# A change to a kernel

A Trainium2 kernel in Tile. Each change is traced through the code before it is run; then its result is given, and at the end why.

## The inputs

From the reference program:

~~~python
D_MODEL = 1024
BATCH = 1
SEQ = 512
DEPTH = 1
A_HEADS = 8
A_HEAD_DIM = 64
A_WIDTH = A_HEADS * A_HEAD_DIM
MOBA_BLOCK = 256
MOBA_TOPK = 3
MOBA_QCHUNK = 32
ROPE_THETA = 10000.0
B_HEADS = 4
B_HEAD_DIM = 128
B_WIDTH = B_HEADS * B_HEAD_DIM
MLSTM_CHUNK = 64
CONV_WIDTH = 4
D_FF = ((8 * D_MODEL + 3 * 256 - 1) // (3 * 256)) * 256
NORM_EPS = 1e-6
IN_SIZES = [A_WIDTH, A_WIDTH, A_WIDTH,
            2 * B_WIDTH,
            B_WIDTH, B_WIDTH,
            B_HEADS, B_HEADS,
            D_MODEL, D_MODEL]
IN_WIDTH = sum(IN_SIZES)
IN_SPLITS = [int(s) for s in np.cumsum(IN_SIZES)[:-1]]
CHUNK = 64
QBLK = 128
A_QBLK = CHUNK
HEAD_DIM = 64
A_DIM = A_HEADS * HEAD_DIM
IDX_HEADS = 8
IDX_DIM = 64
TOPK_MAX = 256
B_HEADS_2 = 8
B_DIM = B_HEADS_2 * HEAD_DIM
C_HEADS = 4
C_HEAD_DIM = 128
C_DIM = C_HEADS * C_HEAD_DIM
N_MEM = 256
N_BRANCH = 3
D_FF_2 = ((8 * D_MODEL // 3 + 255) // 256) * 256
REL_BUCKETS = 32
REL_MAX_DIST = 128
EPS = 1e-6
N_IN = sum(SPLIT_SIZES)
def setup_inputs(seed=0):
    out = dict(first_inputs(seed))
    for name, value in second_inputs(seed + 1).items():
        if name != "x":
            out[name + "_2"] = value
    return out
def setup_inputs(seed=0):
    import zlib
    import numpy as np
    out = dict(_drawn_inputs(seed))
    spreads = {}
    factors = {'b_igate': 64.0,
     'mlstm_norm_g': 3.429,
     'b_gate_2': 8.0,
     'g_mem_2': 8.0,
     'g_mix_post_2': 3.449,
     'g_ffn_pre_2': 3.342,
     'g_ffn_post_2': 16.196,
     'rel_bias_2': 4.226}
    for name, (base, spread) in spreads.items():
        noise = np.random.default_rng([zlib.crc32(name.encode()), seed]).standard_normal(out[name].shape)
        drawn = base * np.exp(spread * noise) if base else spread * noise
        out[name] = __import__('jax').numpy.asarray(drawn.astype(out[name].dtype))
    for name, factor in factors.items():
        out[name] = (out[name] * factor).astype(out[name].dtype)
    return out
~~~

## The kernel

This version passes the check below. Parts that the changes do not touch are left out, as marked.

~~~python
import math
from contextlib import ExitStack
import numpy as np
import concourse.bass as bass
import concourse.tile as tile
from concourse import mybir
F32 = mybir.dt.float32
F32R = mybir.dt.float32r
BF16 = mybir.dt.bfloat16
AF = mybir.ActivationFunctionType
ALU = mybir.AluOpType
AX = mybir.AxisListType
PSUM = bass.MemoryType.PSUM
DRAM = bass.MemoryType.DRAM
P = 128
S = 512
D = 1024
KD = D // P
NT = S // P
DFF = 2816
FF_PARTS = (8, 7, 7)
EPS = 1e-6
NEG = -1.0e30
SENT = -3.0e38
INADM = -2.0e38
VEC_ORDER = (("norm_mix_g", 8), ("norm_ffn_g", 8), ("norm_final_g", 8), ("mlstm_norm_g", 4),
             ("conv_w", 32), ("g_mix_pre_2", 8), ("b_gate_2", 24), ("g_mem_2", 8),
             ("g_mix_post_2", 8), ("g_ffn_pre_2", 8), ("g_ffn_post_2", 8))
VOFF, _o = {}, 0
for _n, _w in VEC_ORDER:
    VOFF[_n] = _o
    _o += _w
NVEC = _o
def weight_plan():
    plan = []
    def fm(name, mat, cols, r0=0, kt=8):
        n = len(cols) // P
        L = kt * P
        step = 2 if kt == 4 else 1
        for i in range(0, n, step):
            blocks = [(r0, kt, cols[j * P:(j + 1) * P]) for j in range(i, min(i + step, n))]
            plan.append((name, mat, L, blocks))
    def tm(name, mat, cols):
        w = len(cols) // 2
        for c in range(2):
            cc = cols[c * w:(c + 1) * w]
            for r0 in (0, 512):
                plan.append((name, mat, 4 * w, [(r0, 4, cc)]))
    def rg(a, n):
        return list(range(a, a + n))
    def ffn(name, up, down):
        f0 = 0
        for np_ in FF_PARTS:
            cols = []
            for j in range(f0, f0 + np_):
                cols += rg(j * P, P) + rg(DFF + j * P, P)
            fm(name + "_up", up, cols)
            fm(name + "_dn", down, rg(0, D), r0=f0 * P, kt=np_)
            f0 += np_
    w = "w_in"
    tm("va", w, rg(1024, 512))
    for c in range(4):
        fm("ka", w, rg(512 + P * c, P))
        fm("qa", w, rg(P * c, P))
    fm("qkb", w, rg(1536, 1024))
    tm("vb", w, rg(2560, 256) + rg(3584, 4) + rg(2816, 256) + rg(3588, 4))
    fm("ob", w, rg(3072, 512))
    for g in range(2):
        fm("ga", w, rg(3592 + 512 * g, 512))
        fm("pa", "w_proj_a", rg(512 * g, 512), kt=4)
    for g in range(2):
        fm("gb", w, rg(4616 + 512 * g, 512))
        fm("pb", "w_proj_b", rg(512 * g, 512), kt=4)
    fm("wo", "w_out", rg(0, D))
    ffn("f1", "w_gate_up", "w_down")
    m = "w_mem_kv_2"
    fm("mk", m, rg(0, 512))
    tm("mv", m, rg(512, 512))
    w = "w_in_2"
    fm("iq", w, rg(1536, 512) + rg(2048, 64) + rg(2048, 64))
    tm("av", w, rg(1024, 512) + rg(2112, 8))
    fm("cq", w, rg(3656, 512))
    fm("bk", w, rg(2632, 512))
    fm("bq", w, rg(2120, 512))
    tm("bv", w, rg(3144, 512))
    for g in range(2):
        fm("gc", w, rg(4168 + 2048 + 512 * g, 512))
        fm("uc", "w_up_c_2", rg(512 * g, 512), kt=4)
    for c in range(4):
        fm("ak", w, rg(512 + P * c, P))
        fm("aq", w, rg(P * c, P))
    for g in range(2):
        fm("gb2", w, rg(4168 + 1024 + 512 * g, 512))
        fm("ub", "w_up_b_2", rg(512 * g, 512), kt=4)
    for g in range(2):
        fm("ga2", w, rg(4168 + 512 * g, 512))
        fm("ua", "w_up_a_2", rg(512 * g, 512), kt=4)
    fm("wo2", "w_out_2", rg(0, D))
    ffn("f2", "w_ffn_in_2", "w_ffn_out_2")
    return plan
USE = {}
POOLSQ = "01111111"
MOBA_C = 0
DSA_C = 0
CUT = 4
TOKEN_MAJOR = ("va", "vb", "mv", "av", "bv")
LNEXP = "natural_log_exp_and_others"
EXPTANH = "exp_and_others"
class Build:
    def __init__(self, tc, ctx, ins, out):
        self.tc, self.nc, self.ins, self.out = tc, tc.nc, ins, out
        self.table = None
        self.sb = ctx.enter_context(tc.tile_pool(name="sb", bufs=1))
        self.ps = ctx.enter_context(tc.tile_pool(name="ps", bufs=1, space=PSUM))
        self.dr = ctx.enter_context(tc.tile_pool(name="dr", bufs=1, space=DRAM))
        self.cnt = 0
        self.hooks = []
        self.hold = 0.0
        self.later = []
        self.evq = []
        self.active = []
    def load_table(self, name, *after):
        with ExitStack() as order:
            for i in after:
                order.enter_context(self.tc.issue_after(i))
            self.table = self.nc.scalar.preload_act_table_set(name).ins
    def load_lnexp(self, *after):
        self.load_table(LNEXP, *after)
    def act(self, out, in_, func, **kw):
        if func in (AF.Exp, AF.Ln, AF.Tanh):
            with self.tc.issue_after(self.table):
                r = self.nc.scalar.activation(out, in_, func, **kw)
            self.last_exp = r.ins
            return r
        return self.nc.scalar.activation(out, in_, func, **kw)
    def act_group(self, calls, func):
        with self.tc.issue_after(self.last_exp):
            for out, in_, kw in calls:
                r = self.nc.scalar.activation(out, in_, func, **kw)
        self.load_lnexp(r.ins)
        self.hold = 1.1
    def t(self, tag, shape, dt=F32, bufs=1):
        self.cnt += 1
        n = 1
        for d in shape[1:]:
            n *= d
        n *= 2 if dt == BF16 else 4
        o = USE.get(tag, (0, 0))
        USE[tag] = (max(o[0], n), max(o[1], bufs))
        return self.sb.tile(shape, dt, tag=tag, name=f"{tag}_{self.cnt}", bufs=bufs)
    def bank(self, tag, bufs):
        self.cnt += 1
        return self.ps.tile([P, 512], F32, tag=tag, name=f"p{tag}_{self.cnt}", bufs=bufs)
    def bk_d(self):
        return self.bank("d", 3)
    def bk_s(self):
        return self.bank("s", 3)
    def bk_t(self):
        return self.bank("t", 1)
    def bk_o(self):
        return self.bank("o", 1)
    def tmp(self, shape=None, dt=F32):
        return self.t("tmp", shape or [P, S], dt, bufs=4)
    def sm(self, w):
        return self.t("small", [P, w], F32, bufs=24)
    def start(self, gen, rate=1):
        self.active.append([gen, rate, 0.0])
    def pump(self, amount=1.0):
        if self.hold > 0.0:
            self.hold -= amount
            return
        for a in list(self.active):
            a[2] += a[1] * amount
            while a[2] >= 1.0:
                a[2] -= 1.0
                try:
                    next(a[0])
                except StopIteration:
                    self.active.remove(a)
                    break
    def finish(self, gen):
        for a in list(self.active):
            if a[0] is gen:
                for _ in gen:
                    pass
                self.active.remove(a)
    def init_weights(self):
        self.halves = []
        off = 0
        self.chunks = []
        for ci, (name, mat, L, blocks) in enumerate(weight_plan()):
            H = len(blocks)
            self.chunks.append((off, H, L))
            for j, (r0, kt, cols) in enumerate(blocks):
                self.halves.append((name, ci, j, L, kt, len(cols)))
            off += P * H * L
        self.raw = {}
        self.split = {}
        self.wi = 0
        self.next_dma = 0
        self.next_split = 0
    def emit_dma(self):
        ci = self.next_dma
        if ci >= len(self.chunks):
            return
        off, H, L = self.chunks[ci]
        r = self.t("raw", [P, H * L], F32, bufs=2)
        src = self.ins["wts"][off:off + P * H * L].rearrange("(p f) -> p f", p=P)
        for w in self.pieces(ci, H * L):
            self.nc.sync.dma_start(r[:, w], src[:, w])
        self.raw[ci] = r
        self.next_dma += 1
    @staticmethod
    def pieces(ci, n):
        m = n // (4 if ci < 1 else 2 if ci < 2 else 1)
        return [slice(a, a + m) for a in range(0, n, m)]
    def emit_split(self):
        i = self.next_split
        if i >= len(self.halves):
            return
        name, ci, j, L, kt, w = self.halves[i]
        while self.next_dma <= min(ci + 1, len(self.chunks) - 1):
            self.emit_dma()
        parts = []
        n = (kt + CUT - 1) // CUT
        for k0 in range(0, kt, n):
            m = min(n, kt - k0) * w
            hi = self.t("whi", [P, m], F32R, bufs=2 * CUT)
            lo = self.t("wlo", [P, m], F32R, bufs=2 * CUT)
            r = self.raw[ci][:, j * L + k0 * w:j * L + k0 * w + m]
            self.nc.scalar.copy(hi, r)
            self.nc.vector.tensor_sub(lo, r, hi.bitcast(F32))
            parts += [(hi[:, a:a + w], lo[:, a:a + w]) for a in range(0, m, w)]
        self.split[i] = parts
        self.next_split += 1
    def next_half(self, expect):
        i = self.wi
        name, ci, j, L, kt, w = self.halves[i]
        assert name == expect, (name, expect)
        ahead = 0 if expect in TOKEN_MAJOR else 1
        while self.next_split <= i + ahead and self.next_split < len(self.halves):
            self.emit_split()
        self.wi += 1
        return self.split.pop(i)
    def done_tile(self, evac):
        self.evq.append(evac)
        if self.hooks:
            self.hooks.pop(0)()
        if not self.hooks:
            while self.evq:
                self.evq.pop(0)()
        for e in self.later:
            e[0] -= 1
        while self.later and self.later[0][0] <= 0:
            self.later.pop(0)[1]()
    def fm(self, name, rhs_hi, rhs_lo, evac, N=S, k0=0):
        ws = self.next_half(name)
        ps = self.bk_d()
        mm = self.nc.tensor.matmul
        for k, (hi, lo) in enumerate(ws):
            xh, xl = rhs_hi(k0 + k), rhs_lo(k0 + k)
            mm(ps[:, :N], hi, xh, start=(k == 0), stop=False)
            mm(ps[:, :N], hi, xl, start=False, stop=False)
            mm(ps[:, :N], lo, xh, start=False, stop=(k == len(ws) - 1))
            self.pump(N / 4096.0)
        self.done_tile(lambda: evac(ps))
    def tmaj(self, name, xh, xl, ntok, evac):
        mm = self.nc.tensor.matmul
        for c in range(2):
            ws = [self.next_half(name) for _ in range(2)]
            w = ws[0][0][0].shape[1]
            for t0 in range(0, ntok, 2):
                pss = [self.bk_d() for _ in range(2)]
                for kh in range(2):
                    for i in range(2):
                        for k, (hi, lo) in enumerate(ws[kh]):
                            kk = kh * 4 + k
                            st = kh == 0 and k == 0
                            en = kh == 1 and k == 3
                            sl = slice((t0 + i) * P, (t0 + i + 1) * P)
                            mm(pss[i][:, :w], xh[:, kk, sl], hi, start=st, stop=False)
                            mm(pss[i][:, :w], xh[:, kk, sl], lo, start=False, stop=False)
                            mm(pss[i][:, :w], xl[:, kk, sl], hi, start=False, stop=en)
                            self.pump(1 / 16.0)
                    if t0 + 2 >= ntok:
                        self.emit_split()
                for i in range(2):
                    self.done_tile((lambda ps, tk: lambda: evac(c, tk, ps, w))(pss[i], t0 + i))
    def split_to(self, hi, lo, src, g=None):
        nc = self.nc
        if g is None:
            nc.scalar.copy(hi, src)
            nc.vector.tensor_sub(lo, src, hi.bitcast(F32))
        else:
            self.act(hi, src, AF.Copy, scale=g)
            nc.vector.scalar_tensor_tensor(lo, src, g, hi.bitcast(F32), op0=ALU.mult,
                                           op1=ALU.subtract)
    def pair_tiles(self, *tags):
        ts = [self.quad(tag) if tag in ("G", "Y") else self.t(tag, [P, 4, S], F32R) for tag in tags]
        return lambda h: ts[h // 4][h % 4] if isinstance(ts[h // 4], list) else ts[h // 4][:, h % 4, :]
    def quad(self, tag, dt=F32R, shape=None):
        return [self.t(tag, shape or [P, S], dt, bufs=4) for _ in range(4)]
    def stack_heads(self, dst, c, src):
        nc = self.nc
        for h, a, b in ((2 * c, slice(0, 64), slice(64, 128)), (2 * c + 1, slice(64, 128), slice(0, 64))):
            d = dst(h)
            nc.scalar.copy(d[a, :], src[a, :])
            nc.vector.tensor_sub(d[b, :], src[a, :], d[a, :].bitcast(F32))
    def twin_heads(self, hi, lo, c, src):
        nc = self.nc
        for h, a, b in ((2 * c, slice(0, 64), slice(64, 128)), (2 * c + 1, slice(64, 128), slice(0, 64))):
            d, e = hi(h), lo(h)
            nc.scalar.copy(d[a, :], src[a, :])
            nc.vector.tensor_sub(e[a, :], src[a, :], d[a, :].bitcast(F32))
            for x in (d, e):
                nc.sync.dma_start(x[b, :].bitcast(F32), x[a, :].bitcast(F32))
    def qk(self, out, q, khi, klo):
        mm = self.nc.tensor.matmul
        mm(out, q, khi, start=True, stop=False)
        mm(out, q, klo, start=False, stop=True)
    def vec(self, name, k):
        o = VOFF[name] + k
        return self.vecs[:, o:o + 1]
    def sq_add(self, acc, src, first, g=1.0, eng=None):
        nc = self.nc
        if first:
            self.act(acc, src, AF.Square, scale=g)
        else:
            q = self.tmp()[:, :acc.shape[1]]
            self.act(q, src, AF.Square, scale=g)
            (eng or nc.vector).tensor_add(acc, acc, q)
    def rsqrt_small(self, out, ms, w):
        nc = self.nc
        y, a, b, c = self.sm(w), self.sm(w), self.sm(w), self.sm(w)
        self.act(a, ms, AF.Ln)
        self.act(y, a, AF.Exp, scale=-0.5)
        nc.vector.tensor_mul(b, y, y)
        nc.vector.scalar_tensor_tensor(c, b, -0.5, ms, op0=ALU.mult, op1=ALU.mult)
        nc.vector.scalar_tensor_tensor(out, c, 1.5, y, op0=ALU.add, op1=ALU.mult)
    def bcast_rows(self, ps, cols, n=NT):
        for j in range(n):
            self.nc.tensor.matmul(ps[:, j * P:(j + 1) * P], cols(j).to_broadcast([P, P]),
                                  self.ident, start=True, stop=True)
    def stat_hooks(self, acc, tag, ntok=NT, copy=True):
        accs = acc if isinstance(acc, list) else [acc]
        nc = self.nc
        res = {}
        def cols():
            ps = self.bk_t()
            for j in range(ntok):
                for i, a in enumerate(accs):
                    nc.tensor.matmul(ps[:, j:j + 1], a[:, j * P:(j + 1) * P], self.ones[:, 0:1],
                                     start=(i == 0), stop=(i == len(accs) - 1))
            ms = self.sm(ntok)
            nc.vector.tensor_scalar(ms, ps[:, :ntok], 1.0 / D, EPS, op0=ALU.mult, op1=ALU.add)
            r = self.t("rc_" + tag, [P, NT], F32, bufs=2)
            self.rsqrt_small(r[:, :ntok], ms, ntok)
            res["c"] = r
        def rows():
            ps = self.bk_t()
            r = res["c"]
            self.bcast_rows(ps, lambda j: r[:, j:j + 1], ntok)
            if not copy:
                res["R"] = ps
                return
            R = self.t("R", [P, S], F32, bufs=2)
            nc.scalar.copy(R[:, :ntok * P], ps[:, :ntok * P])
            res["R"] = R
        return res, [cols, rows]
    def prologue(self):
        nc, ins = self.nc, self.ins
        self.load_lnexp()
        self.x = self.t("H16", [P, KD, S])
        self.vecs = self.t("vecs", [P, NVEC])
        nc.sync.dma_start(self.vecs, ins["vecs"])
        nc.sync.dma_start(self.x[:, 0:1, :], ins["xT"][:, 0:1, :])
        self.init_weights()
        self.emit_dma()
        for k in range(1, KD):
            nc.sync.dma_start(self.x[:, k, :], ins["xT"][:, k, :])
            if k == 3:
                self.emit_dma()
        cst = self.t("cst", [P, 5 * P])
        nc.sync.dma_start(cst, ins["cst"])
        self.ident, self.tri, self.ntri, self.causal, self.chm = [
            cst[:, i * P:(i + 1) * P] for i in range(5)]
        self.bif = self.t("bif", [P, 8])
        nc.sync.dma_start(self.bif, ins["bif"].to_broadcast([P, 8]))
        self.ones = self.t("ones", [P, P])
        nc.vector.memset(self.ones, 1.0)
        self.nones = self.t("nones", [P, P], F32R)
        nc.vector.tensor_scalar(self.nones, self.ones, -1.0, None, op0=ALU.mult)
        self.ntrir = self.t("ntrir", [P, P], F32R)
        nc.vector.tensor_copy(self.ntrir, self.ntri)
        self.identb = self.t("identb", [P, P], BF16)
        nc.vector.tensor_copy(self.identb, self.ident)
        self.strictb = self.t("strictb", [P, P], BF16)
        nc.vector.tensor_scalar(self.strictb, self.ntri, -NEG, None, op0=ALU.mult)
        self.zb = self.t("zb", [P, P], BF16)
        nc.vector.memset(self.zb, 0.0)
        self.zcol = self.t("zcol", [P, 1])
        nc.vector.memset(self.zcol, 0.0)
        self.half_bias = self.t("hb", [P, 24])
        o = VOFF["b_gate_2"]
        nc.vector.tensor_scalar(self.half_bias, self.vecs[:, o:o + 24], 0.5, None, op0=ALU.mult)
        self.gfg = self.t("gfg", [P, 8])
        o, o2 = VOFF["norm_final_g"], VOFF["g_mix_pre_2"]
        nc.vector.tensor_mul(self.gfg, self.vecs[:, o:o + 8], self.vecs[:, o2:o2 + 8])
        self.rope_t = []
        for i in range(2):
            c = self.t("T", [P, S], F32, bufs=2)
            nc.sync.dma_start(c, ins["rope"][:, i * S:(i + 1) * S])
            self.rope_t.append(c)
    def bias_table(self):
        nc, ins = self.nc, self.ins
        rb = self.t("rb", [32, 8])
        nc.sync.dma_start(rb, ins["rel_bias_2"])
        tab = self.dr.tile([8, 640], F32, tag="tab", name="tab", bufs=1)
        self.tabd = self.dr.tile([8, P, 640], F32, tag="tabd", name="tabd", bufs=1)
        for a, n in ((0, 512), (512, 128)):
            oh = self.t("PT", [32, 512], F32, bufs=4)
            nc.sync.dma_start(oh[:, 0:n], ins["onehot"][:, a:a + n])
            ps = self.bk_s()
            nc.tensor.matmul(ps[0:8, :n], rb, oh[:, 0:n], start=True, stop=True)
            tb = self.t("PT", [8, 512], F32, bufs=4)
            nc.scalar.copy(tb[:, 0:n], ps[0:8, :n])
            nc.sync.dma_start(tab[:, a:a + n], tb[:, 0:n])
        for h in range(8):
            nc.sync.dma_start(self.tabd[h], tab[h:h + 1, :].to_broadcast([P, 640]))
    def new_u(self):
        uh = self.t("uh", [P, KD, S], F32R)
        ul = self.t("ul", [P, KD, S], F32R)
        return uh, ul
    @staticmethod
    def acc_k(t):
        return lambda k: t[:, k, :]
    def gated(self, gname, uname, bias, u, R, y, merged, first, before_up=None, last=None, tanh=False):
        nc = self.nc
        uh, ul = u
        G = {}
        def ev_gate(ps, j):
            gt = G[j] = merged[:, j, :] if first else self.t("G", [P, S], F32, bufs=4)
            nc.vector.tensor_mul(gt, ps, R)
            if tanh:
                self.act(gt, gt, AF.Tanh, bias=self.half_bias[:, bias(j):bias(j) + 1], scale=0.5)
            elif j % 4 == 3:
                self.act_group([(G[i], G[i], {} if bias is None else {"bias": self.vec("b_gate_2", bias(i))})
                                for i in range(j - 3, j + 1)], AF.Sigmoid)
# ... lines 449 to 471 left out
    def merged_parts(self):
        return self.pair_tiles("Ba", "Bb"), self.pair_tiles("Ca", "Cb")
    def softmax_finish(self, Pt, sums, N):
        nc = self.nc
        r = self.sm(1)
        nc.vector.reciprocal(r, sums)
        nc.vector.tensor_scalar(Pt[:, :N], Pt[:, :N], r, None, op0=ALU.mult)
    def transpose_p(self, Pt, qt):
        nc = self.nc
        n = qt + 1
        ps = self.bk_t()
        for kt in range(n):
            nc.tensor.transpose(ps[:, kt * P:(kt + 1) * P], Pt[:, kt * P:(kt + 1) * P], self.ident)
        PT = self.t("PT", [P, S], F32, bufs=4)
        nc.scalar.copy(PT[:, :n * P], ps[:, :n * P])
        return PT
    def pv_pair(self, o, v, c, qt, PTs):
        nc = self.nc
        for kt in range(qt + 1):
            for hh in range(2):
                h = 2 * c + hh
                nc.tensor.matmul(o[64 * hh:64 * hh + 64, qt * P:(qt + 1) * P],
                                 v[:, kt, h * 64:(h + 1) * 64], PTs[hh][:, kt * P:(kt + 1) * P],
                                 start=(kt == 0), stop=(kt == qt))
    def pipeline(self, units, stages, ready=None):
        n = len(units)
        for step in range(n + len(stages) - 1):
            while ready is not None and step < n and units[step]["c"] not in ready:
                yield
            for i in range(len(stages)):
                u = step - i
                if 0 <= u < n:
                    stages[i](units[u])
            yield
    def moba(self, q, khi, klo, va, y, ready):
# ... lines 507 to 515 left out
        def s0(u):
            c, qt, h = u["c"], u["qt"], 2 * u["c"] + u["hh"]
            N = P * (qt + 1)
            s = u["s"] = self.bk_s()
            W = max(N, 256)
# ... lines 521 to 541 left out
        def s1(u):
            qt = u["qt"]
            N = P * (qt + 1)
            s = u["s"]
            Pt = u["P"] = self.t("P", [P, S], F32, bufs=5)
            sm = u["sum"] = self.sm(2)
            if qt < 2:
                self.act(Pt[:, :N], s[:, :N], AF.Exp, bias=u["nb"], scale=sc, accum_out=sm[:, 0:1])
            else:
                self.act(Pt[:, :256], s[:, :256], AF.Exp, bias=u["nb0"], scale=sc, accum_out=sm[:, 0:1])
                self.act(Pt[:, 256:N], s[:, 256:N], AF.Exp, bias=u["nb"], scale=sc, accum_out=sm[:, 1:2])
        def s2(u):
            qt = u["qt"]
            sm = u["sum"]
            if qt >= 2:
                t = self.sm(1)
                nc.vector.tensor_add(t, sm[:, 0:1], sm[:, 1:2])
            else:
                t = sm[:, 0:1]
            self.softmax_finish(u["P"], t, P * (qt + 1))
        def s3(u):
            pts[u["hh"]] = u["PT"] = self.transpose_p(u["P"], u["qt"])
        def s4(u):
            c, qt = u["c"], u["qt"]
            if u["hh"] == 0:
                u["peer"] = None
                return
            if qt == 0:
                o[c] = self.bk_o()
            prev = units[units.index(u) - 1]
            self.pv_pair(o[c], va, c, qt, [prev["PT"], u["PT"]])
            if qt == 3:
                self.split_to(y[0][:, c, :], y[1][:, c, :], o[c])
        yield from self.pipeline(units, [s0, s1, s2, lambda u: None, s3, s4], ready)
    def mlstm(self, qb, kb, vb, gif, num, st):
# ... lines 577 to 588 left out
        ps = self.bk_s()
# ... lines 590 to 593 left out
        F = st["F"] = self.t("mF", [P, NT, 4])
# ... lines 595 to 604 left out
        def rows(h):
            crow = self.bk_t()
            self.bcast_rows(crow, lambda j: cc[:, j, h:h + 1])
            M = Ms[h] = self.t("A", [P, S], F32, bufs=2)
            nc.vector.tensor_tensor_scan(M, crow, self.zcol.to_broadcast([P, S]), 0.0, ALU.max, ALU.max)
            for j in range(NT):
                q = self.tmp()
                nc.vector.tensor_tensor_reduce(q[:, :P], M[:, j * P:(j + 1) * P], self.ident, 1.0, 0.0,
                                               ALU.mult, ALU.max, Mc[:, j, h:h + 1])
        units = [dict(h=h, j=j) for h in range(4) for j in range(NT)]
        def s0(u):
            h, j = u["h"], u["j"]
            if j == 0 and h < 3:
                rows(h + 1)
            N = S - P * j
            W = u["W"] = self.t("P", [P, S], F32, bufs=5)
            self.act(W[:, :N], Ms[h][:, j * P:], AF.Exp, bias=cc[:, j, h:h + 1], scale=-1.0)
            nc.gpsimd.affine_select(W[:, :P], W[:, :P], pattern=[[1, P]], compare_op=ALU.is_ge, fill=0.0,
                                    base=0, channel_multiplier=-1)
            s = u["s"] = self.bk_s()
            nc.tensor.matmul(s[:, :N], kb[:, h, j * P:(j + 1) * P], qb[:, h, j * P:], start=True, stop=True)
        def s1(u):
            N = S - P * u["j"]
            sc = u["sc"] = self.t("PT", [P, S], F32, bufs=4)
            nc.vector.scalar_tensor_tensor(sc[:, :N], u["s"][:, :N], dsc, u["W"][:, :N], op0=ALU.mult, op1=ALU.mult)
        def s2(u):
# ... lines 631 to 635 left out
            W = P + 1
# ... lines 637 to 646 left out
        def s3(u):
            h = u["h"]
            if u["j"] == 3:
                q = self.tmp()
                for t in range(NT):
                    self.act(q[:, t * P:(t + 1) * P], num[h][:, t, :], AF.Square, accum_out=msq[:, t, h:h + 1])
# ... lines 653 to 693 left out
    def index_scores(self, iq, ikh, ikl, iw, score):
        nc = self.nc
        units = [dict(qt=qt, h=h) for qt in (1, 2, 3) for h in range(8)]
        def s0(u):
            qt, h = u["qt"], u["h"]
            N = P * (qt + 1)
            s = u["s"] = self.bk_s()
            self.qk(s[:, :N], iq(h)[:, qt * P:(qt + 1) * P], ikh[:, :N], ikl[:, :N])
        def s1(u):
            N = P * (u["qt"] + 1)
            r = u["r"] = self.t("P", [P, S], F32, bufs=5)
            self.act(r[:, :N], u["s"][:, :N], AF.Relu, scale=0.125)
        def s2(u):
            qt, h = u["qt"], u["h"]
            N = P * (qt + 1)
            sc = score[qt]
            w = iw[:, qt, h:h + 1]
            if h == 0:
                nc.vector.tensor_scalar(sc, u["r"][:, :N], w, None, op0=ALU.mult)
            else:
                nc.vector.scalar_tensor_tensor(sc, u["r"][:, :N], w, sc, op0=ALU.mult, op1=ALU.add)
            if h == 7:
                nc.vector.memset(sc[0:64, N - 64:N], INADM)
        yield from self.pipeline(units, [s0, s1, s2])
    def topk(self, score, mask):
        nc = self.nc
        for qt in (1, 2, 3):
            sc = score[qt]
            for r in range(16):
                m8 = self.t("m8", [P, 8], F32, bufs=2)
                nc.vector.max(m8, sc)
                nc.vector.match_replace(sc, m8, sc, SENT)
                yield
            nc.vector.tensor_scalar(sc, sc, SENT, 1.0, op0=ALU.is_equal, op1=ALU.subtract)
            nc.vector.tensor_scalar(mask[qt], sc, -NEG, None, op0=ALU.mult)
            yield
    def dsa(self, aq, akh, akl, av, mask, y, ready):
# ... lines 731 to 733 left out
        def load_T(h):
            T[h] = self.t("T", [P, S], F32, bufs=2)
            src = bass.AP(tensor=self.tabd.tensor, offset=self.tabd.offset + h * P * 640 + 127,
                          ap=[[639, P], [1, S]])
            nc.sync.dma_start(T[h], src)
        def s0(u):
            c, qt, h = u["c"], u["qt"], 2 * u["c"] + u["hh"]
            N = P * (qt + 1)
# ... lines 742 to 744 left out
            W = max(N, 256)
            self.qk(s[:, :W], aq(h)[:, qt * P:(qt + 1) * P], akh(h)[:, :W], akl(h)[:, :W])
            L = u["P"] = self.t("P", [P, S], F32, bufs=5)
# ... lines 748 to 754 left out
        def s1(u):
            N = P * (u["qt"] + 1)
            sm = u["sum"] = self.sm(1)
            self.act(u["P"][:, :N], u["P"][:, :N], AF.Exp, bias=u["nb"], accum_out=sm)
        def s2(u):
            self.softmax_finish(u["P"], u["sum"], P * (u["qt"] + 1))
        def s3(u):
            u["PT"] = self.transpose_p(u["P"], u["qt"])
        def s4(u):
            c, qt = u["c"], u["qt"]
            if u["hh"] == 0:
                return
            if qt == 0:
                o[c] = self.bk_o()
            prev = units[units.index(u) - 1]
            self.pv_pair(o[c], av, c, qt, [prev["PT"], u["PT"]])
            if qt == 3:
                y.append(self.t("Y", [P, S], F32, bufs=4))
                nc.scalar.copy(y[c], o[c])
        yield from self.pipeline(units, [s0, s1, s2, s3, s4], ready)
    def stick(self, bk, bqh, bql, bv, y):
# ... lines 776 to 778 left out
        def s0(u):
            c, kt, h = u["c"], u["kt"], 2 * u["c"] + u["hh"]
            N = S - P * kt
            W = max(N, 256)
# ... lines 783 to 792 left out
            if kt < 3:
                hi = u["hi"] = self.t("P", [P, S], F32R, bufs=5)
                lo = u["lo"] = self.t("P", [P, S], F32R, bufs=5)
                self.split_to(hi[:, :N], lo[:, :N], a)
        def s1(u):
            c, kt, h = u["c"], u["kt"], 2 * u["c"] + u["hh"]
            N = S - P * kt
# ... lines 800 to 802 left out
            else:
                for part in (u["hi"], u["lo"]):
                    nc.tensor.matmul(z[:, :N], self.ntrir, part[:, :N], start=False, stop=True,
                                     skip_group_check=True)
# ... lines 807 to 817 left out
        def s2(u):
# ... lines 819 to 826 left out
            N = S - P * kt
# ... lines 828 to 835 left out
    def memattn(self, cq, mk, mv, y):
# ... lines 837 to 840 left out
        def s0(u):
            h, g = u["h"], u["g"]
            s = u["s"] = self.bk_s()
            for i in range(2):
                q0 = (2 * g + i) * P
                nc.tensor.matmul(s[:, 256 * i:256 * (i + 1)], cq[:, h, q0:q0 + P], mk[:, h, :], start=True, stop=True)
            m = self.sm(2)
            nc.vector.reduce_max(m, s.rearrange("p (a b) -> p a b", a=2), axis=AX.X)
            nb = u["nb"] = self.sm(2)
            nc.vector.tensor_scalar(nb, m, -sc, None, op0=ALU.mult)
        def s1(u):
            Pt = u["P"] = self.t("P", [P, S], F32, bufs=5)
            sm = u["sum"] = self.sm(2)
            for i in range(2):
                self.act(Pt[:, 256 * i:256 * (i + 1)], u["s"][:, 256 * i:256 * (i + 1)], AF.Exp,
                                     bias=u["nb"][:, i:i + 1], scale=sc, accum_out=sm[:, i:i + 1])
        def s2(u):
            r = self.sm(2)
            nc.vector.reciprocal(r, u["sum"])
            Pt = u["P"]
            for i in range(2):
                w = Pt[:, 256 * i:256 * (i + 1)]
                nc.vector.tensor_scalar(w, w, r[:, i:i + 1], None, op0=ALU.mult)
        def s2b(u):
            Pt = u["P"]
            ps = self.bk_t()
            for kt in range(2):
                for i in range(2):
                    nc.tensor.transpose(ps[:, (2 * kt + i) * P:(2 * kt + i + 1) * P],
                                        Pt[:, 256 * i + kt * P:256 * i + (kt + 1) * P], self.ident)
            PT = u["PT"] = self.t("PT", [P, S], F32, bufs=4)
            nc.scalar.copy(PT, ps)
        def s3(u):
            h, g = u["h"], u["g"]
            if g == 0:
                o[h] = self.bk_o()
            for kt in range(2):
                nc.tensor.matmul(o[h][:, 256 * g:256 * (g + 1)], mv[:, kt, h * P:(h + 1) * P],
                                 u["PT"][:, 256 * kt:256 * (kt + 1)], start=(kt == 0), stop=(kt == 1))
            if g == 1:
                self.split_to(y[0][:, h, :], y[1][:, h, :], o[h])
# ... lines 882 to 889 left out
            def ev_g(ps, j):
                a = self.tmp()
                nc.vector.tensor_mul(a, ps, st["R"])
                self.last_silu = self.act(a, a, AF.Silu).ins
                sil[j] = a
            def ev_u(ps, j):
                b = self.tmp()
                nc.vector.tensor_mul(b, ps, st["R"])
                a = sil.pop(j)
                nc.vector.tensor_mul(a, a, b)
                self.split_to(ah(j), al(j), a)
# ... lines 901 to 921 left out
        def rope_scale():
            hooks[1]()
            nc.vector.tensor_mul(cosR, cosR, st["R"])
            nc.vector.tensor_mul(sinR, sinR, st["R"])
# ... lines 926 to 928 left out
        def ev_va(c, tk, ps, w):
            self.act(va[:, tk, c * w:(c + 1) * w], ps[:, :w], AF.Copy, scale=st["c"][:, tk:tk + 1])
# ... lines 931 to 960 left out
        def ev_qkb(ps, j):
            z = self.tmp()
            nc.vector.tensor_mul(z, ps, R)
            full = qb if j < 4 else kb
            o = full[:, j % 4, :]
            cw = lambda i: self.vec("conv_w", i * 8 + j)
            self.act(o, z, AF.Copy, scale=cw(3))
            for i, sh in ((2, 1), (1, 2), (0, 3)):
                nc.vector.scalar_tensor_tensor(o[:, sh:], z[:, :S - sh], cw(i), o[:, sh:],
                                               op0=ALU.mult, op1=ALU.add)
            if j % 4 == 3:
                self.act_group([(full, full, {})], AF.Silu)
# ... lines 973 to 977 left out
        def ev_vb(c, tk, ps, w):
            s_ = rc[:, tk:tk + 1]
            self.act(vb[:, tk, 2 * c:2 * c + 2, 0:P], ps[:, 0:256].rearrange("p (h d) -> p h d", h=2), AF.Copy, scale=s_)
            self.act(gif[:, tk, 4 * c:4 * c + 4], ps[:, 256:260], AF.Copy, scale=s_)
# ... lines 982 to 997 left out
        def before_up():
            self.finish(g_out)
        def last(j):
            if j == 0:
                mp["m"] = self.merged_parts()
            mh, mlo = mp["m"]
            self.split_to(mh(j), mlo(j), merged[:, j, :])
# ... lines 1005 to 1010 left out
        def ev_wo(ps, k):
            nc.vector.tensor_add(h[:, k, :], h[:, k, :], ps)
            self.split_to(uh[:, k, :], ul[:, k, :], h[:, k, :], self.vec("norm_ffn_g", k))
            self.sq_add(acc, h[:, k, :], k == 0)
# ... lines 1015 to 1018 left out
        def ev_dn(ps, k, p):
            nc.vector.tensor_add(h[:, k, :], h[:, k, :], ps)
            if p == 2:
                if k == 0:
                    nx["a1"], nx["a2"] = self.t("A", [P, S], F32, bufs=2), self.t("A", [P, S], F32, bufs=2)
                    nx["u"] = self.new_u()
                g = self.gfg[:, k:k + 1]
                self.split_to(nx["u"][0][:, k, :], nx["u"][1][:, k, :], h[:, k, :], g)
                self.sq_add(nx["a1"], h[:, k, :], k == 0)
                self.sq_add(nx["a2"], h[:, k, :], k == 0, self.vec("norm_final_g", k))
        def part_hook(p):
            if p == 0:
                self.mem_load()
            if p == 2:
                self.load_lnexp(self.last_silu)
                self.mem_stats()
        self.ffn("f1", u, st, ev_dn, part_hook)
        return nx
    def mem_load(self):
        m = self.quad("Y", F32, [P, 2, 256])
        for i in range(4):
            self.nc.sync.dma_start(m[i], self.ins["memT"][:, 2 * i:2 * i + 2, :])
        self.mem = lambda k: m[k // 2][:, k % 2, :]
    def mem_stats(self):
        nc = self.nc
        mh, mlo = self.t("Yh", [P, KD, 256], F32R), self.t("Yl", [P, KD, 256], F32R)
        acc = self.t("macc", [P, 256])
        for k in range(KD):
            self.split_to(mh[:, k, :], mlo[:, k, :], self.mem(k), self.vec("g_mem_2", k))
            self.sq_add(acc, self.mem(k), k == 0)
        self.mst, self.hooks = self.stat_hooks(acc, "m", 2)
        self.mu = mh, mlo
    def block2(self, nx):
# ... lines 1052 to 1080 left out
        def rows(key):
            ps = self.bk_t()
            self.bcast_rows(ps, lambda j: st[key][:, j:j + 1])
            r = st["R" + key] = self.t("R", [P, S], F32, bufs=2)
            nc.scalar.copy(r, ps)
# ... lines 1086 to 1092 left out
        x2d = self.dr.tile([P, KD, S], F32, tag="x2d", name="x2d", bufs=1)
        def residual():
            rows("c1")
            for k in range(KD):
                nc.vector.scalar_tensor_tensor(h[:, k, :], h[:, k, :], self.vec("norm_final_g", k), st["Rc1"],
                                               op0=ALU.mult, op1=ALU.mult)
                if k % 2 == 1:
                    nc.sync.dma_start(x2d[:, k - 1:k + 1, :], h[:, k - 1:k + 1, :])
        self.later = [[1, residual]]
        iq = self.pair_tiles("Ca", "Cb")
        def ev_iq(ps, c):
            t = self.tmp()
            nc.vector.tensor_mul(t, ps, st["R"])
            self.stack_heads(iq, c, t)
# ... lines 1107 to 1109 left out
        def ev_ik(ps):
            t = self.tmp()
            nc.vector.tensor_mul(t, ps, st["R"])
            self.split_to(ikh, ikl, t)
# ... lines 1114 to 1117 left out
        def ev_av(c, tk, ps, w):
            s_ = rc[:, tk:tk + 1]
            if c == 0:
                self.act(av[:, tk, 0:260], ps[:, 0:260], AF.Copy, scale=s_)
            else:
                self.act(av[:, tk, 260:512], ps[:, 0:252], AF.Copy, scale=s_)
                nc.vector.tensor_scalar(iw[:, tk, :], ps[:, 252:260], s_, 8.0 ** -0.5, op0=ALU.mult, op1=ALU.mult)
# ... lines 1125 to 1137 left out
        def stack_evac(dst, ps, c):
            t = self.tmp()
            nc.vector.tensor_mul(t, ps, R)
            self.stack_heads(dst, c, t)
# ... lines 1142 to 1148 left out
        def ev_bq(ps, c):
            t = self.tmp()
            nc.vector.scalar_tensor_tensor(t, ps, 0.125, R, op0=ALU.mult, op1=ALU.mult)
            self.twin_heads(bqh, bql, c, t)
# ... lines 1153 to 1172 left out
        def ev_ak(ps, c):
            t = self.tmp()
            nc.vector.tensor_mul(t, ps, R)
            self.twin_heads(akh, akl, c, t)
# ... lines 1177 to 1188 left out
        def before_up():
            self.finish(g_dsa)
            y = (self.t("Yh", [P, 4, S], F32R), self.t("Yl", [P, 4, S], F32R))
            for c in range(4):
                self.split_to(y[0][:, c, :], y[1][:, c, :], yds[c])
            return y
        def last(j):
            if j == 0:
                mp["m"] = self.merged_parts()
            mh, mlo = mp["m"]
            self.split_to(mh(j), mlo(j), merged[:, j, :], 0.5)
# ... lines 1200 to 1204 left out
        X = lambda k: (xa if k < 4 else xb)[:, k % 4, :]
# ... lines 1206 to 1208 left out
        def ev_post(dst, ps, k, acc, g):
            if k == KD - 1:
                q = last_sq["q"] = self.tmp()
                self.act(q, ps, AF.Square)
            else:
                self.sq_add(acc, ps, k == 0)
            self.act(dst, ps, AF.Copy, scale=g)
# ... lines 1216 to 1254 left out
    def run(self):
        self.prologue()
        self.block2(self.block1())
        assert self.wi == len(self.halves)
def emit(tc, ins, out):
    with ExitStack() as ctx:
        b = Build(tc, ctx, ins, out)
        if True:
            b.run()
def host_arrays(inp):
# ... lines 1265 to 1268 left out
    for name, mat, L, blocks in weight_plan():
        if mat not in mats:
            mats[mat] = g[mat][0]
        W = mats[mat]
# ... lines 1273 to 1276 left out
    def fmaj(a):
        return np.ascontiguousarray(a.T.reshape(-1, P, a.shape[0]).transpose(1, 0, 2))
# ... lines 1279 to 1304 left out
_ORDER = ["wts", "xT", "memT", "vecs", "bif", "rel_bias_2", "cst", "rope", "onehot"]
def kernel(**inputs):
# ... lines 1307 to 1311 left out
    for name in _ORDER:
        a = np.ascontiguousarray(host[name])
        arrays[f"in_{name}"] = a
        aps[name] = nc.dram_tensor(f"in_{name}", a.shape, mybir.dt.from_np(a.dtype), kind="ExternalInput").ap()
    out = nc.dram_tensor("out_0", (P, KD, S), F32, kind="ExternalOutput").ap()
# ... lines 1317 to 1322 left out
~~~

## The check

Each version is built for the chip and then run in the instruction-level simulator with its race detector on. The run must end, and the outputs must be finite and agree with the reference within bounds. A version can fail by a data race, a semaphore race, a deadlock, NaN or inf, wrong values, a read of memory that it has not written, or a refusal by the build. The simulator fills memory that was never written with NaN and refuses most reads of bytes that still belong to an earlier tile. Tile gives a tile its slot at its first write; tiles of one tag take their slots in the order in which the code first writes them, while other ready work may be reordered; a deadlock over slots is found when the kernel is built.

## Change 1, to the kernel above

~~~diff
--- before.py
+++ after.py
@@ -102,7 +102,7 @@
 POOLSQ = "01111111"
 MOBA_C = 0
 DSA_C = 0
-CUT = 4
+CUT = 2
 TOKEN_MAJOR = ("va", "vb", "mv", "av", "bv")
 LNEXP = "natural_log_exp_and_others"
 EXPTANH = "exp_and_others"
@@ -225,8 +225,8 @@
         n = (kt + CUT - 1) // CUT
         for k0 in range(0, kt, n):
             m = min(n, kt - k0) * w
-            hi = self.t("whi", [P, m], F32R, bufs=2 * CUT)
-            lo = self.t("wlo", [P, m], F32R, bufs=2 * CUT)
+            hi = self.t("whi", [P, m], F32R, bufs=3)
+            lo = self.t("wlo", [P, m], F32R, bufs=3)
             r = self.raw[ci][:, j * L + k0 * w:j * L + k0 * w + m]
             self.nc.scalar.copy(hi, r)
             self.nc.vector.tensor_sub(lo, r, hi.bitcast(F32))
~~~

### Trace

1. The diff by hunk.
 - Hunk 1: `CUT` goes 4 to 2, so `n = (kt + CUT - 1) // CUT` grows and each half is cut into at most two pieces.
 - Hunk 2: the tags `whi` and `wlo` go from `2 * CUT` = 8 slots to 3 slots each. The SBUF shapes `[P, m]` change with n. No PSUM tag is changed.

2. Piece sizes.
 - kt=8: n=4, pieces at k0=0 and 4, m = 4*128 = 512.
 - kt=7: n=4, pieces of 4 and 3 blocks, m = 512 and 384.
 - kt=4, feature-major: n=2, two pieces of m=256.
 - kt=4, token-major `va`: w=256, n=2, two pieces of m=512. For `vb` and `av`, w=260 and m=520.
 - `parts` still yields kt pairs, since the steps of w run from 0 to m. The `r` slice starts at `j * L + k0 * w` and is m long; for kt=7 it ends at 4*128+384 = 896 = L. Indices hold.

3. Does the space grow? The largest piece was 260 columns = 1040 bytes, padded to a slot of 1056, times 16 slots = 16896 bytes. It is now 520 columns = 2080 bytes, times 6 = 12480 bytes. It shrinks, so space is no concern.

4. Operands: `scalar.copy(hi, r)` and `tensor_sub(lo, r, hi.bitcast(F32))` keep engine, memory and dtype, with equal lengths on both sides. Every byte that a matmul reads from `hi` and `lo` is still written by this pair.

5. How many pieces must be live in `fm`? `ahead` is 1, so half i+1 is split before the matmuls of half i: pieces i.0, i.1, (i+1).0, (i+1).1. The fourth needs the slot of i.0. Its readers are the first matmuls of half i (k=0..3 for kt=8 or 7, k=0 and 1 for kt=4), which need only i.0 and a `d` bank. They can run without the fourth piece, so this path gets tighter but holds no cycle of its own.

6. How many must be live in `tmaj`? `ws = [self.next_half(name) for _ in range(2)]` takes two halves before any matmul. With `ahead` = 0 each call splits one half unless it is split already. Each half gives two pieces: A0, A1 for kh=0 and B0, B1 for kh=1. That is four `whi` tiles against three slots. In the old code, four pieces per half times two halves is 8, exactly `2 * CUT`.

7. By hand for `va`, the first weights in the plan, c=0. `whi` first writes: A0 takes slot 0, A1 slot 1, B0 slot 2. B1 must wait until A0, the oldest, or another of the three is released. `wlo` does the same.

8. When are A0 and A1 released? The loop is `for t0 in range(0, ntok, 2)`. Trip t0=0 reads ws[0] and then ws[1]; trip t0=2 reads ws[0] again at kh=0. With ntok=4, the last readers of A0 and A1 are in trip t0=2, and those of B0 in its kh=1 part. The call giving ntok lies in left-out block1. Printed lines settle the count all the same: `pv_pair` reads `v[:, kt, ...]` for kt up to qt=3, and `S // P` = 4, so `va` needs four token tiles.

9. Could the scheduler hoist the t0=2, kh=0 matmuls ahead of t0=0, kh=1? That would free A0 were PSUM free. `bk_d` has 3 slots. Trip t0=0 holds two, started at kh=0 and closed only by `en = kh == 1 and k == 3`. Trip t0=2 asks for two more: i=0 gets the third slot, i=1 needs one of the first two. Those are released only after the evacuation of t0=0, hence after its kh=1, k=2 and 3 matmuls, which read B1.

10. The cycle closes on every order: the write of B1 waits for a `whi` slot; A0 and A1 wait for the t0=2, i=1 matmuls; these wait for a `d` bank; the bank waits for the evacuation of t0=0; that waits for matmuls reading B1. B0 gives no way out, since its last reader is later still.

11. Remaining place: `emit_split()` at `t0 + 2 >= ntok` asks for further pieces in the last trip. It only adds pressure after the failure. The changed tags have no hand-written semaphores, and slot reuse waits for release, so no race or stale read comes first.

12. Weighing: the only fault found is the slot cycle in the first token-major group, and it does not depend on schedule. The scheduler should find at build time that no instruction can proceed. The forecast is a deadlock over the `whi`/`wlo` slots.

Verdict before the run: it deadlocks (chance of passing: 3 in 100).

### Result

The version deadlocked.

~~~text
DeadlockException: Deadlock detected!
Tile pd_50_248 (needed by I-261, InstMatmult from kernel.py::281) is waiting for a slot of tag 'd' of pool 'ps' (bufs=3); all of that tag's slots are held by pd_47_195, pd_48_196, pd_49_247.
Tile raw_51_273 (needed by I-274, InstDMACopy from kernel.py::210) is waiting for a slot of tag 'raw' of pool 'sb' (bufs=2); all of that tag's slots are held by raw_25_128, raw_4_76.
Tile whi_28_134 (needed by I-136, InstTensorCopy from kernel.py::231) is waiting for a slot of tag 'whi' of pool 'sb' (bufs=3); all of that tag's slots are held by whi_21_114, whi_23_118, whi_26_130.
If the tiles on a line above must be live at the same time, raise bufs= for their tag or give some of them another tag.
  line 1317, in kernel: with tile.TileContext(nc, schedule_with_timeline_sim=True) as tc:
~~~

## Trying a fix

Steps 6 to 10 found it: whi_28_134 is B1, refused by whi_21_114, whi_23_118 and whi_26_130 (A0, A1, B0), and pd_50_248 is the second bank of trip t0=2. The repair must hold two halves of two pieces: four slots per tag.

~~~diff
--- before.py
+++ after.py
@@ -226,6 +226,6 @@
         for k0 in range(0, kt, n):
             m = min(n, kt - k0) * w
-            hi = self.t("whi", [P, m], F32R, bufs=3)
-            lo = self.t("wlo", [P, m], F32R, bufs=3)
+            hi = self.t("whi", [P, m], F32R, bufs=2 * CUT)
+            lo = self.t("wlo", [P, m], F32R, bufs=2 * CUT)
             r = self.raw[ci][:, j * L + k0 * w:j * L + k0 * w + m]
             self.nc.scalar.copy(hi, r)
~~~

`2 * CUT` is now 4, so A0, A1, B0 and B1 are live together. The `emit_split()` calls of the last trip reuse A's slots after its kh=0 reads and B's after kh=1; `fm` keeps halves i and i+1. The space is 8 slots of 2080 bytes, 16640, slightly less than in the passing kernel. The remaining risk is coarser release of slots in left-out code, which looks small because every half still makes at most two pieces. Chance of passing: 95 in 100.

The patched version passed the check.

The patched version passed the check, which confirms that four slots per tag suffice here; it was not run on a chip. The patch cures the fault by giving the pieces the slots they need. It gives up the three-slot part of the change and its saving: four slots per tag of 2080 bytes are 16640 in all. `CUT = 2` stays. No other printed place needs mending.

## Why change 1 failed

The rule that decides the case: tiles that are live at the same time each need a slot of their tag, and a slot comes back only after its tile's last access, here its last reader. Before the change, `bufs=2 * CUT` with `CUT` at 4 held exactly the two halves that `tmaj` fetches. The literal 3 broke that tie, while the shortage of `d` banks kept later readers from running early.

The `raw` line of the message is a consequence: `raw_4_76` holds the chunk from which the piece that has no slot is to be split, so `raw_51_273` gets no slot either.

On a chip. The build stops while the instructions are being ordered, so no program exists and nothing reaches a chip.

The trace in hindsight. Steps 6 to 10 decided it, and they hold: four pieces against three slots, closed through the three `d` banks. The passing run bears this out, since the patched version changes only the slot count of `whi` and `wlo`.

Step 8 leaned on left-out block1 for `ntok` and inferred 4 from `pv_pair`; the waiting `pd_50_248` fits that. The trace did not foresee the `raw` wait, which is a consequence. It named no second fault, and the patched version showed none.

To carry over. When a change recuts a tile into pieces and also resets `bufs`, count the pieces that the widest user fetches before its first release, here two halves in `tmaj`, and follow whether that release itself waits for another tag's slot, such as a `d` bank.
